# Hand-ordered FFN chunk loop: gate/up weight sums, splits, staging and down-weight sums issued at fixed points in program order

A Trainium2 kernel in Tile, reviewed for correctness before it was run.

## The reference

~~~python
import math, functools
import jax, jax.numpy as jnp
from jax import lax
import numpy as np
D_MODEL = 1024
BATCH = 1
SEQ = 1024
DEPTH = 1
DEC_BATCH = 8
DEC_SEQ = 4
PAST_LEN = 4096
PAGE_SIZE = 128
ATTN_WIDTH = D_MODEL // 2
HEAD_DIM = 64
N_HEADS = ATTN_WIDTH // HEAD_DIM
N_KV_HEADS = 2
GROUP = N_HEADS // N_KV_HEADS
KV_WIDTH = N_KV_HEADS * HEAD_DIM
WINDOW = 128
POOL_WIDTH = D_MODEL - ATTN_WIDTH
POOL_WINDOWS = (2, 4, 8, 16)
N_POOL_GROUPS = len(POOL_WINDOWS)
POOL_GROUP_WIDTH = POOL_WIDTH // N_POOL_GROUPS
POOL_STATE = max(POOL_WINDOWS) - 1
IN_WIDTH = ATTN_WIDTH + 2 * KV_WIDTH + POOL_WIDTH
MIX_WIDTH = ATTN_WIDTH + POOL_WIDTH
D_FF = ((8 * D_MODEL + 3 * 256 - 1) // (3 * 256)) * 256
PLE_DIM = 256
EPS = 1e-6
kernel_name = "hymba_pool_swa_sink_decoder_step"
def _rms(x, g):
    xf = x.astype(jnp.float32)
    y = xf * lax.rsqrt(jnp.mean(xf * xf, axis=-1, keepdims=True) + EPS)
    return (y * g.astype(jnp.float32)).astype(x.dtype)
def _sink_attention(q, k, v, mask, sinks):
    s = jnp.einsum('bnqhgd,bnkhd->bnhgqk', q, k).astype(jnp.float32) * (HEAD_DIM ** -0.5)
    s = jnp.where(mask[None, :, None, None], s, -jnp.inf)
    sink = sinks.astype(jnp.float32)[None, None, :, :, None, None]
    m = jnp.maximum(jnp.max(s, axis=-1, keepdims=True), sink)
    p = jnp.exp(s - m)
    denom = jnp.sum(p, axis=-1, keepdims=True) + jnp.exp(sink - m)
    w = (p / denom).astype(v.dtype)
    return jnp.einsum('bnhgqk,bnkhd->bnqhgd', w, v)
def _swa_prompt(q, k, v, sinks):
    B, S, _ = q.shape
    nb = S // WINDOW
    qb = q.reshape(B, nb, WINDOW, N_KV_HEADS, GROUP, HEAD_DIM)
    k = k.reshape(B, S, N_KV_HEADS, HEAD_DIM)
    v = v.reshape(B, S, N_KV_HEADS, HEAD_DIM)
    pad = jnp.zeros((B, WINDOW, N_KV_HEADS, HEAD_DIM), k.dtype)
    kp = jnp.concatenate([pad, k], axis=1)[:, :S]
    vp = jnp.concatenate([pad, v], axis=1)[:, :S]
    kb = jnp.concatenate([kp.reshape(B, nb, WINDOW, N_KV_HEADS, HEAD_DIM),
                          k.reshape(B, nb, WINDOW, N_KV_HEADS, HEAD_DIM)], axis=2)
    vb = jnp.concatenate([vp.reshape(B, nb, WINDOW, N_KV_HEADS, HEAD_DIM),
                          v.reshape(B, nb, WINDOW, N_KV_HEADS, HEAD_DIM)], axis=2)
    a = jnp.arange(WINDOW)[:, None]
    c = jnp.arange(2 * WINDOW)[None, :]
    d = a + WINDOW - c
    blk = jnp.arange(nb)[:, None, None]
    mask = (d >= 0)[None] & (d < WINDOW)[None] & (blk * WINDOW + c[None] - WINDOW >= 0)
    o = _sink_attention(qb, kb, vb, mask, sinks).reshape(B, S, ATTN_WIDTH)
    return o, k[:, -WINDOW:], v[:, -WINDOW:]
def _swa_sample(q, k, v, k_buf, v_buf, sinks):
    B, S, _ = q.shape
    qb = q.reshape(B, 1, S, N_KV_HEADS, GROUP, HEAD_DIM)
    k_ext = jnp.concatenate([k_buf, k.reshape(B, S, N_KV_HEADS, HEAD_DIM)], axis=1)
    v_ext = jnp.concatenate([v_buf, v.reshape(B, S, N_KV_HEADS, HEAD_DIM)], axis=1)
    j = jnp.arange(S)[:, None]
    c = jnp.arange(WINDOW + S)[None, :]
    d = j + WINDOW - c
    mask = ((d >= 0) & (d < WINDOW))[None]
    o = _sink_attention(qb, k_ext[:, None], v_ext[:, None], mask, sinks).reshape(B, S, ATTN_WIDTH)
    return o, k_ext[:, -WINDOW:], v_ext[:, -WINDOW:]
def _pool_mixer(u, prev, pos0, w_pool, pool_scale):
    B, S, C = u.shape
    P = prev.shape[1]
    ext = jnp.concatenate([prev, u], axis=1)
    cs = jnp.concatenate([jnp.zeros((B, 1, C), jnp.float32),
                          jnp.cumsum(ext.astype(jnp.float32), axis=1)], axis=1)
    pos = pos0 + jnp.arange(S)
    parts = []
    for g, w in enumerate(POOL_WINDOWS):
        sl = slice(g * POOL_GROUP_WIDTH, (g + 1) * POOL_GROUP_WIDTH)
        tot = cs[:, P + 1:P + 1 + S, sl] - cs[:, P + 1 - w:P + 1 - w + S, sl]
        cnt = jnp.minimum(w, pos + 1).astype(jnp.float32)
        parts.append(tot / cnt[None, :, None])
    mean = jnp.concatenate(parts, axis=-1)
    dlt = (mean - u.astype(jnp.float32)).astype(u.dtype).reshape(B, S, N_POOL_GROUPS, POOL_GROUP_WIDTH)
    y = jnp.einsum('bsgc,gcd->bsgd', dlt, w_pool).reshape(B, S, C) * pool_scale
    return y, ext[:, -POOL_STATE:]
def _layer(x, p, attn_fn, pool_prev, pos0, n_mix_pre, n_mix_post, n_ffn_pre, n_ffn_post,
           w_in, w_out, w_pool, pool_scale, w_gate, w_up, w_down, w_ple, w_ple_gate):
    h = _rms(x, n_mix_pre)
    z = h @ w_in
    q = z[..., :ATTN_WIDTH]
    k = z[..., ATTN_WIDTH:ATTN_WIDTH + KV_WIDTH]
    v = z[..., ATTN_WIDTH + KV_WIDTH:ATTN_WIDTH + 2 * KV_WIDTH]
    u = z[..., ATTN_WIDTH + 2 * KV_WIDTH:]
    a, k_state, v_state = attn_fn(q, k, v)
    m, pool_state = _pool_mixer(u, pool_prev, pos0, w_pool, pool_scale)
    mix = jnp.concatenate([a, m], axis=-1) @ w_out
    x = x + _rms(mix, n_mix_post)
    f = _rms(x, n_ffn_pre)
    f = (jax.nn.silu(f @ w_gate) * (f @ w_up)) @ w_down
    x = x + _rms(f, n_ffn_post)
    x = x + jax.nn.sigmoid(x @ w_ple_gate) * (p @ w_ple)
    return x, k_state, v_state, pool_state
def setup_inputs(seed: int = 0) -> dict:
    key = jax.random.key(seed)
    ks = jax.random.split(key, 24)
    f32 = jnp.float32
    def nrm(k, shape, scale):
        return jax.random.normal(k, shape, f32) * scale
    def gain(k, shape):
        return 1.0 + 0.1 * jax.random.normal(k, shape, f32)
    return {
        "x_prompt": nrm(ks[0], (BATCH, SEQ, D_MODEL), 1.0),
        "x_sample": nrm(ks[1], (DEC_BATCH, DEC_SEQ, D_MODEL), 1.0),
        "p_prompt": nrm(ks[2], (DEPTH, BATCH, SEQ, PLE_DIM), 1.0),
        "p_sample": nrm(ks[3], (DEPTH, DEC_BATCH, DEC_SEQ, PLE_DIM), 1.0),
        "cache_k": nrm(ks[4], (DEPTH, DEC_BATCH, WINDOW, N_KV_HEADS, HEAD_DIM), 1.0),
        "cache_v": nrm(ks[5], (DEPTH, DEC_BATCH, WINDOW, N_KV_HEADS, HEAD_DIM), 1.0),
        "state_pool": nrm(ks[6], (DEPTH, DEC_BATCH, POOL_STATE, POOL_WIDTH), 1.0),
        "norm_mix_pre": gain(ks[7], (DEPTH, D_MODEL)),
        "norm_mix_post": gain(ks[8], (DEPTH, D_MODEL)),
        "norm_ffn_pre": gain(ks[9], (DEPTH, D_MODEL)),
        "norm_ffn_post": gain(ks[10], (DEPTH, D_MODEL)),
        "w_in": nrm(ks[11], (DEPTH, D_MODEL, IN_WIDTH), D_MODEL ** -0.5),
        "w_out": nrm(ks[12], (DEPTH, MIX_WIDTH, D_MODEL), MIX_WIDTH ** -0.5),
        "attn_sinks": nrm(ks[13], (DEPTH, N_HEADS), 0.5),
        "w_pool": nrm(ks[14], (DEPTH, N_POOL_GROUPS, POOL_GROUP_WIDTH, POOL_GROUP_WIDTH), POOL_GROUP_WIDTH ** -0.5),
        "pool_scale": gain(ks[15], (DEPTH, POOL_WIDTH)),
        "w_gate": nrm(ks[16], (DEPTH, D_MODEL, D_FF), D_MODEL ** -0.5),
        "w_up": nrm(ks[17], (DEPTH, D_MODEL, D_FF), D_MODEL ** -0.5),
        "w_down": nrm(ks[18], (DEPTH, D_FF, D_MODEL), D_FF ** -0.5),
        "w_ple": nrm(ks[19], (DEPTH, PLE_DIM, D_MODEL), PLE_DIM ** -0.5),
        "w_ple_gate": nrm(ks[20], (DEPTH, D_MODEL, D_MODEL), D_MODEL ** -0.5),
    }
def reference(x_prompt, x_sample, p_prompt, p_sample, cache_k, cache_v, state_pool,
              norm_mix_pre, norm_mix_post, norm_ffn_pre, norm_ffn_post, w_in, w_out,
              attn_sinks, w_pool, pool_scale, w_gate, w_up, w_down, w_ple, w_ple_gate):
    yp = x_prompt
    ys = x_sample
    kp_l, vp_l, sp_l, ks_l, vs_l, ss_l = [], [], [], [], [], []
    pool_zero = jnp.zeros((x_prompt.shape[0], POOL_STATE, POOL_WIDTH), x_prompt.dtype)
    for i in range(DEPTH):
        lw = (norm_mix_pre[i], norm_mix_post[i], norm_ffn_pre[i], norm_ffn_post[i],
              w_in[i], w_out[i], w_pool[i], pool_scale[i], w_gate[i], w_up[i], w_down[i],
              w_ple[i], w_ple_gate[i])
        sinks = attn_sinks[i].reshape(N_KV_HEADS, GROUP)
        yp, kp, vp, sp = _layer(yp, p_prompt[i], functools.partial(_swa_prompt, sinks=sinks),
                                pool_zero, 0, *lw)
        attn_s = functools.partial(_swa_sample, k_buf=cache_k[i], v_buf=cache_v[i], sinks=sinks)
        ys, kss, vss, sss = _layer(ys, p_sample[i], attn_s, state_pool[i], PAST_LEN, *lw)
        kp_l.append(kp); vp_l.append(vp); sp_l.append(sp)
        ks_l.append(kss); vs_l.append(vss); ss_l.append(sss)
    k_prompt = jnp.stack(kp_l)
    v_prompt = jnp.stack(vp_l)
    pool_prompt = jnp.stack(sp_l)
    k_sample = jnp.stack(ks_l)
    v_sample = jnp.stack(vs_l)
    pool_sample = jnp.stack(ss_l)
    return (yp, ys, k_prompt, v_prompt, pool_prompt, k_sample, v_sample, pool_sample)
_drawn_inputs = setup_inputs
def setup_inputs(seed=0):
    import zlib
    import numpy as np
    out = dict(_drawn_inputs(seed))
    spreads = {}
    factors = {'attn_sinks': 8.0}
    for name, (base, spread) in spreads.items():
        noise = np.random.default_rng([zlib.crc32(name.encode()), seed]).standard_normal(out[name].shape)
        drawn = base * np.exp(spread * noise) if base else spread * noise
        out[name] = __import__('jax').numpy.asarray(drawn.astype(out[name].dtype))
    for name, factor in factors.items():
        out[name] = (out[name] * factor).astype(out[name].dtype)
    return out
~~~

## The kernel before

This version passed the check below.

Parts that the change does not touch are left out, as marked.

~~~python
from contextlib import ExitStack
import numpy as np
import concourse.bass as bass
import concourse.tile as tile
from concourse import mybir
from concourse._compat import with_exitstack
from concourse.masks import make_identity
F32 = mybir.dt.float32
F32R = mybir.dt.float32r
AF = mybir.ActivationFunctionType
ALU = mybir.AluOpType
AX = mybir.AxisListType
NOSYNC = mybir.DependencyInfo(mybir.DependencyClass.NoSync, mybir.DependencyReason.DATA)
P = 128
D = 1024
KC = D // P
SEQ = 1024
NDEC, DSEQ = 8, 4
T = SEQ + NDEC * DSEQ
G = 3
N = T // G
NS = (N,) * G
OFF = tuple(N * g for g in range(G + 1))
NX = N
TB = 3
WIN = 128
NB = SEQ // WIN
PW = (2, 4, 8, 16)
PST = 15
FFC = 22
SLAB = 2
NSLAB = FFC // SLAB
QN = T // 4
HN = 2 * QN
PITCH = 320
PARTS = {0: ((1, 0, 0, 352),), 1: ((0, 352, 0, 176), (1, 352, 176, 176)), 2: ((0, 0, 0, 352),)}
FIRST = 14
LOOK = 4
PLE = 256
EPS = 1e-6
NEG = -1.0e30
UPRE = 16
UEXT = PST + DSEQ
ULEN = UPRE + SEQ + NDEC * UEXT
W_PAIRS = 4
W_RAW = 3
ROWS = 11
WARM = 8
A_SLOTS = 28
@with_exitstack
def trunk_kernel(
# ... lines 52 to 59 left out
    w_gu,
    w_dn,
    w_pg,
    w_ple,
# ... lines 64 to 81 left out
):
    nc = tc.nc
    te, ve, se, ge = nc.tensor, nc.vector, nc.scalar, nc.gpsimd
    cpool = ctx.enter_context(tc.tile_pool(name="cpool", bufs=1))
    wpool = ctx.enter_context(tc.tile_pool(name="wpool", bufs=1))
    apool = ctx.enter_context(tc.tile_pool(name="apool", bufs=1))
    spool = ctx.enter_context(tc.tile_pool(name="spool", bufs=2))
    singles = ExitStack()
    psum = [singles.enter_context(tc.tile_pool(name="psum", bufs=8, space=bass.MemoryType.PSUM))]
    dpool = ctx.enter_context(tc.tile_pool(name="dpool", bufs=1, space=bass.MemoryType.DRAM))
# ... lines 92 to 95 left out
    def act_tile(shape, dt=F32, s="a"):
        return apool.tile(shape, dt, tag="a", bufs=A_SLOTS, name=nm(s))
    def half(g, dt=F32, s="h"):
        return act_tile([P, 4, NS[g]], dt, s)
    pinned = [False]
    def mt(out, src):
        ins = te.transpose(out, src, ident)
        if pinned[0]:
            tc.keep_in_program_order(ins)
    def mm(*args, **kw):
        ins = te.matmul(*args, **kw)
        if pinned[0]:
            tc.keep_in_program_order(ins)
    def pair():
        return psum[0].tile([P, 2, 512], F32, tag="p", name=nm("b"))
    def bank():
        return psum[0].tile([P, 512], F32, tag="b", name=nm("b"))
    def tmp(n, s="t", dt=F32):
        return spool.tile([P, n], dt, tag="row", bufs=ROWS, name=nm(s), padded_shape=[P, HN])
    def row(s="r"):
        return tmp(HN, s).rearrange("p (i n) -> p i n", n=QN)
    def runs(dt=F32, s="f"):
        return act_tile([P, 4, PITCH], dt, s)[:, :, :QN]
    def by_chunk(a):
        return a.rearrange("p (c i) n -> p c i n", i=2)
    def const(shape, src=None, s="c", dt=F32):
        t = cpool.tile(shape, dt, name=nm(s))
        if src is not None:
            nc.scalar.dma_start(t, src)
        return t
    gn = const([P, 4, KC], gains)
    psc, skp, skd = const([P, 4]), const([P, 8]), const([P, 2])
    ident = const([P, P])
    make_identity(nc, ident)
    ones = const([P, P])
    ge.memset(ones, 1.0)
    mean_r = const([P, P], dt=F32R)
    ge.tensor_scalar(mean_r, ones, 1.0 / D, None, op0=ALU.mult)
    epst = const([P, 1])
    ge.memset(epst, EPS)
    plan = []
    fixed = [False]
    def fix(ins):
        if fixed[0]:
            tc.keep_in_program_order(ins)
    def split(hi, lo, src):
        fix(se.copy(hi, src))
        fix(ve.tensor_tensor(lo, src, hi.bitcast(F32), op=ALU.subtract))
    raws, pairs = {}, {}
    in_a = set()
    queued = []
    def queue(ins):
        if queued and queued[0] is not None:
            tc.add_manual_dep(ins.ins, queued[0], NOSYNC, reason="order of loads")
        if queued:
            queued[0] = ins.ins.name
    def w_load(j):
        if j >= len(plan) or j in raws:
            return
        src, shape = plan[j]
        t = act_tile(shape) if j in in_a else wpool.tile(shape, F32, tag="wr", bufs=W_RAW, name=nm("wr"))
        queue(nc.sync.dma_start(t, src))
        raws[j] = t
    def w_tile(shape, s):
        return wpool.tile(shape, F32R, tag="wp", bufs=2 * W_PAIRS, name=nm(s))
    def w_split(j, home=None):
        if j >= len(plan) or j in pairs:
            return
        w_load(j)
        shape = plan[j][1]
        hi, lo = (home(shape, F32R) if home else w_tile(shape, s) for s in ("wh", "wl"))
        split(hi, lo, raws[j])
        pairs[j] = (hi, lo)
    def weights(j, ahead=W_PAIRS - 1):
        for i in range(j, j + ahead + 1):
            w_split(i)
            w_load(i + 1)
        return pairs[j]
    def add_plan(src, shape):
        plan.append((src, shape))
        return len(plan) - 1
    U0 = [add_plan(w_in[6 + c], [P, KC, P]) for c in range(4)]
    WK = add_plan(w_in[0], [P, KC, P])
    WV = add_plan(w_in[1], [P, KC, P])
    WQ = [add_plan(w_in[2 + c], [P, KC, P]) for c in range(4)]
    WOP = [add_plan(w_out_a[1, j], [P, 4, 256]) for j in range(2)]
    WOA, WO = [], []
    for _ in range(2):
        WOA.append([add_plan(w_out_a[0, j], [P, 4, 256]) for j in range(2)])
        WO.append([None] * 4 + [add_plan(w_out_b[m], [P, KC, P]) for m in range(4)])
    ITEMS = []
    def item(kind, *js):
        ITEMS.append((kind, js))
        return len(ITEMS) - 1
    def direct_item(src, shape):
        return item("direct", add_plan(src, shape))
    def row_plan(c, i):
        return add_plan(w_gu[c, i], [P, KC, P])
    AHEAD = [(c, (0,)) for c in range(FIRST)]
    AHEAD += [(c, (1,)) for c in range(FIRST)]
    AHEAD += [(c, (0, 1)) for c in range(FIRST, FFC)]
    WA = [item("direct", row_plan(c, 0)) for c, _ in AHEAD]
    WG = []
    for c in range(FFC):
        jg, ju = row_plan(c, 0), row_plan(c, 1)
        in_a.add(ju)
        WG.append((item("half", ju, 4), item("sums", jg, ju)))
    SETS = [list(range(i, min(i + 2, NSLAB))) for i in range(0, NSLAB, 2)]
    DOWN = ("P1", "P2", "S2", "S3", "P4", "S1", "S4")
    PLAIN = {"P1": "11", "P2": "12", "P4": "22"}
    DFORM = ("S3", "S1", "S2", "S4")
    OPERAND = {"P1": "B11", "P2": "B21", "P4": "T4", "S2": "T2", "S3": "T3", "S1": "T1", "S4": "B22"}
    WDN = {}
    down_d = [dpool.tile([P, len(ps), 4, 512], F32, name=nm("dd")) for ps in SETS]
    def down_quarter(q, e):
        ps = SETS[e]
        r, c = int(q[1]) - 1, int(q[0]) - 1
        return w_dn[ps[0] : ps[0] + len(ps), c, :, r, :].rearrange("s p n -> p s n")
    for k in DOWN:
        for e, ps in enumerate(SETS):
            if k in PLAIN:
                src = down_quarter(PLAIN[k], e)
            else:
                src = down_d[e][:, :, DFORM.index(k), :]
            WDN[k, e] = direct_item(src, [P, len(ps), 512])
    PAIRS = ((5, 4), (7, 6), (1, 0), (3, 2))
    FORMS = ("S2", "S4", "S3", "S1")
    LATE = ("S4", "S1", "S2", "S3", "P4")
    gate_d = [dpool.tile([P, 4, 2, 512], F32, name=nm("gd")) for _ in range(4)]
    WE, W1, W2 = {}, {}, {}
    for a, _ in PAIRS:
        if a in (5, 1):
            WE[a // 4] = direct_item(w_ple[a // 4], [P, 2, 512])
        j = add_plan(w_pg[a], [P, KC, P])
        W1[a] = [item("half", j, k) for k in (0, 4)]
    for k in LATE:
        for n, (a, b) in enumerate(PAIRS):
            if k == "P4":
                W2[k, a] = item("half", add_plan(w_pg[b][:, 4:8, :], [P, 4, P]), 0)
            else:
                W2[k, a] = item("loaded", gate_d[n][:, FORMS.index(k)])
    made = {}
    until = [WG[0][1] + 1]
    def plans(kind, js):
        return () if kind == "loaded" else js[:1] if kind == "half" else js
    def need(k, ahead=LOOK):
        for i in range(len(made), max(k + 1, min(k + ahead + 1, until[0]))):
            kind, js = ITEMS[i]
            if kind == "loaded":
                made[i] = w_tile([P, 2, 512], "wf")
                queue(nc.sync.dma_start(made[i].bitcast(F32), js[0]))
                continue
            for j in plans(kind, js):
                w_load(j)
            if kind == "direct":
                w_split(js[0], act_tile if i in WE.values() else None)
                made[i] = pairs[js[0]]
            elif kind == "half":
                t = w_tile([P, KC, P], "w2")
                made[i] = t[:, 0:4, :], t[:, 4:8, :]
                split(*made[i], raws[js[0]][:, js[1] : js[1] + 4, :])
            else:
                made[i] = w_sums(*(raws[j] for j in js))
            for kind, js in ITEMS[i + 1 : i + 3]:
                for j in plans(kind, js):
                    w_load(j)
        return made[k]
    now, dve = [0.0], [0.0]
    chains = []
    share = [0.6]
    def step(ch):
        try:
            load, wait = next(ch[0])
        except StopIteration:
            chains.remove(ch)
            return
        dve[0] = max(dve[0], now[0]) + load / share[0]
        ch[1] = dve[0] + wait
    def turn(n):
        now[0] += n
        for ch in [ch for ch in chains if ch[2]] or list(chains):
            while ch in chains and ch[1] <= now[0]:
                step(ch)
    def chain(steps, wait=0, alone=False):
        chains.append([steps, now[0] + wait, alone])
    def finish(ch_list):
        for ch in ch_list:
            for _ in ch[0]:
                pass
            chains.remove(ch)
    def gemm(ps, ops, start=True, stop=True, onto=False):
        last = len(ops) - 1
        kw = dict(skip_group_check=True) if onto else {}
        start = start and not onto
        for i, (wh, wl, xh, xl) in enumerate(ops):
            mm(ps, wh, xh, start=start and i == 0, stop=False, **kw)
            mm(ps, wh, xl, start=False, stop=False, **kw)
            mm(ps, wl, xh, start=False, stop=stop and i == last, **kw)
            turn(3 * ps.shape[-1] / N)
    def ops8(w, xs):
        wh, wl = w
        return [
            (wh[:, k, :], wl[:, k, :], xs[k // 4][0][:, k % 4, :], xs[k // 4][1][:, k % 4, :])
            for k in range(KC)
        ]
    ordered = [True]
    def order(ins):
        if ordered[0]:
            tc.keep_in_program_order(ins)
    summed = []
    def rstd_steps(acc, wait=8, refine=10):
        n = acc.shape[1]
        hl = [tmp(n, "hl", F32R) for _ in range(2)]
        order(se.copy(hl[0], acc))
        order(ve.tensor_tensor(hl[1], acc, hl[0].bitcast(F32), op=ALU.subtract))
        summed.append(n)
        yield 4, wait
        if n == HN:
            ps = pair()[:, :, :QN]
            two = [ps[:, i, :] for i in range(2)]
        else:
            ps = bank()[:, :n]
            two = [ps]
        m = n // len(two)
        for i, v in enumerate(two):
            for h in range(2):
                mm(v, mean_r, hl[h][:, i * m : (i + 1) * m], start=h == 0, stop=h == 1)
        sq, low = tmp(n, "sq"), tmp(n, "lw")
        def like_ps(a):
            return a.rearrange("p (i n) -> p i n", n=m) if len(two) > 1 else a
        order(se.activation(like_ps(acc), ps, AF.Abs_reciprocal_sqrt, bias=epst))
        order(se.activation(sq, acc, AF.Square))
        order(se.activation(low, acc, AF.Identity, scale=-0.5))
        yield 0, refine
        order(ve.scalar_tensor_tensor(like_ps(sq), ps, epst, like_ps(sq), op0=ALU.add, op1=ALU.mult))
        order(ve.scalar_tensor_tensor(acc, sq, 3.0, low, op0=ALU.subtract, op1=ALU.mult))
        return acc
    def acc_tile(g):
        return tmp(NS[g], "acc")
    def sum_halves(sqs, g, pin=lambda ins: ins):
        a, b = sqs
        add = pin(ve.tensor_tensor(a, a, b, op=ALU.add))
# ... lines 338 to 343 left out
    def bc4(r):
        return r.unsqueeze(1).to_broadcast([P, 4, r.shape[1]])
    def load(dst, src):
        tc.keep_in_program_order(nc.sync.dma_start(dst, src))
    tc.keep_in_program_order(se.activation(const([P, 1]), epst, AF.Abs_reciprocal_sqrt))
    warm = bank()
    for _ in range(WARM):
        te.matmul(warm[:, :P], ones, ones, start=True, stop=True)
    xr = {}
    def x_load(g, h, n=1):
        xr[g, h] = half(g, s="xr")
        for c in range(0, 4, 4 // n):
            cs = slice(c, c + 4 // n)
            k = slice(4 * h + c, 4 * h + c + 4 // n)
            load(xr[g, h][:, cs, :], x[:, k, OFF[g] : OFF[g + 1]])
    xs, acc1, r1 = [[None] * 2 for _ in range(G)], [None] * G, [None] * G
    def x_operand(g, h, behind=False):
        t = xr[g, h]
        hi, lo = half(g, F32R), half(g, F32R)
        for c in range(4):
            gc = gn[:, 0, 4 * h + c : 4 * h + c + 1]
# ... lines 365 to 375 left out
    def u_load(c, h):
        j = U0[c]
        if h == 0:
            shape = plan[j][1]
            raws[j] = act_tile(shape) if c == 3 else wpool.tile(shape, F32, tag="wr", bufs=W_RAW, name=nm("wr"))
# ... lines 381 to 415 left out
    wpl = wpool.tile([P, 4, P], F32, tag="wr", bufs=W_RAW, name="wpl")
# ... lines 417 to 560 left out
    QS = P + DSEQ
# ... lines 562 to 585 left out
    se.copy(vdec, ps[: NDEC * DSEQ, :P])
    def put(o, lo_tok, n):
        v = o[:, : 4 * n].rearrange("p (c t) -> p c t", t=n)
        at = lo_tok
# ... lines 590 to 600 left out
    def softmax(t, nh, scale, sk, nsk):
        mx = spool.tile([P, nh], F32, tag="mx", name=nm("mx"))
        ve.tensor_reduce(mx, t, axis=AX.X, op=ALU.max)
        nmx = spool.tile([P, nh], F32, tag="nmx", name=nm("nmx"))
        ve.scalar_tensor_tensor(nmx, mx, -scale, nsk, op0=ALU.mult, op1=ALU.min)
        es = spool.tile([P, nh], F32, tag="es", name=nm("es"))
        ve.tensor_tensor(es, sk, nmx, op=ALU.add)
        se.activation(es, es, AF.Exp)
        sm = spool.tile([P, nh], F32, tag="sm", name=nm("sm"))
# ... lines 610 to 651 left out
    def turned(b, t):
# ... lines 653 to 664 left out
        return ptx, pty
    def values(b, parts):
        ptx, pty = parts
        heads = [(slice(64 * kv, 64 * kv + 64), slice(4 * kv, 4 * kv + 4)) for kv in range(2)]
# ... lines 669 to 688 left out
    NK = WIN + NDEC * DSEQ
# ... lines 690 to 783 left out
    for a, b in zip(blocks, blocks[1:] + [None]):
# ... lines 785 to 789 left out
        t = t2
    filler(len(fill))
    nc.scalar.dma_start(pp_o, ppo)
    nc.scalar.dma_start(ps_o, pso)
# ... lines 794 to 799 left out
    for g in (2, 1, 0):
        for h in range(2):
            x1[g][h] = half(g, s="x1")
            nc.sync.dma_start(x1[g][h], x[:, 4 * h : 4 * h + 4, OFF[g] : OFF[g + 1]])
    x1d = [[dpool.tile([P, 4, HN], F32, name=nm("x1d")) for _ in range(2)] for _ in range(2)]
    raw = [[None] * 2 for _ in range(2)]
    fx, ready = {}, set()
    def ffn_steps(g):
        r = yield from rstd_steps(acc[g], refine=35 if g == 1 else 10)
        for yh, xh in zip(ys[g], x1[g]):
            ve.tensor_tensor(yh, yh, bc4(r), op=ALU.mult)
            ve.tensor_tensor(xh, xh, yh, op=ALU.add)
            se.activation(yh, xh, AF.Square)
# ... lines 813 to 817 left out
        for h in range(2):
            for b, to, lo, n in PARTS[g]:
                nc.sync.dma_start(x1d[b][h][:, :, to : to + n], x1[g][h][:, :, lo : lo + n])
            for c in range(4):
                k = 4 * h + c
                for b, to, lo, n in PARTS[g]:
                    if raw[b][h] is None:
                        raw[b][h] = [runs(s="fr") for _ in range(2)]
                    while n:
                        i, at = to // QN, to % QN
                        m = min(n, QN - at)
                        ve.scalar_tensor_tensor(
                            raw[b][h][c // 2][:, 2 * (c % 2) + i, at : at + m],
                            x1[g][h][:, c, lo : lo + m],
                            gn[:, 2, k : k + 1],
                            r[:, lo : lo + m],
                            op0=ALU.mult,
                            op1=ALU.mult,
                        )
                        to, lo, n = to + m, lo + m, n - m
            yield 18, 0
        if g:
            i = 2 - g
            for h in range(2):
                key = f"B{h + 1}1"
                if i == 0:
                    fx[key] = [[runs(F32R, "fh") for _ in range(2)] for _ in range(2)]
                for t in range(2):
                    split(*(by_chunk(x[t])[:, :, i, :] for x in (*fx[key], raw[0][h])))
                    yield 5, 0
                ready.add((key, i))
            return
        yield from sum_steps(fx, *raw)
    def sum_steps(to, first, second):
        (b11, b21), (b12, b22) = first, second
        def sums(out, a, b):
            for t in range(2):
                ve.tensor_tensor(out[t], a[t], b[t], op=ALU.subtract)
        def keep(key, src):
            to[key] = [[runs(F32R, "fh") for _ in range(2)] for _ in range(2)]
            for t in range(2):
                split(to[key][0][t], to[key][1][t], src[t])
        sums(b11, b12, b11)
        yield 16, 0
        sums(b12, b22, b12)
        yield 16, 0
        keep("B22", b22)
        yield 16, 0
        sums(b22, b22, b11)
        yield 16, 0
        sums(b21, b21, b22)
        yield 16, 0
        for key, src in (("T4", b21), ("T2", b22), ("T3", b12), ("T1", b11)):
            keep(key, src)
            yield 16, 0
    def operand(key, i=None):
        while (key not in fx) if i is None else ((key, i) not in ready):
            step(chains[0])
        return fx[key]
    pinned[0] = True
    chain(ffn_steps(2), 16, alone=True)
    for m in range(4):
        for g in (1, 0):
            out_attn(m, g)
    for m in range(4, KC):
        weights(WO[1][m], 0)
    for m in range(4, KC):
        out_proj(m, 1)
    chain(ffn_steps(1), 19, alone=True)
    for m in range(4, KC):
        out_proj(m, 0)
        need(0, m - 4)
    chain(ffn_steps(0), 19)
    share[0] = 0.6
    spilled = {}
    evens = []
    def stage(key, pair_, src):
        spilled[key, pair_] = dpool.tile([P, 2, QN], F32, name=nm("xd"))
        nc.sync.dma_start(spilled[key, pair_], src)
    def chunk_put(c, h0, h1):
        def sub(out, a, b):
            ve.tensor_tensor(out, a, b, op=ALU.subtract)
        pair_, slot = c // SLAB, c % SLAB
        if slot == 0:
            stage("B11", pair_, h0)
            t1 = row("t1")
            sub(t1, h1, h0)
            stage("T1", pair_, t1)
            evens[:] = t1, h1
            return
        t1, b12 = evens
        stage("B21", pair_, h0)
        stage("B22", pair_, h1)
        t2, t4 = row("t2"), row("t4")
        sub(t2, h1, t1)
        stage("T2", pair_, t2)
        sub(t4, h0, t2)
        stage("T4", pair_, t4)
        sub(b12, h1, b12)
        stage("T3", pair_, b12)
    def quarter_sums(a1, a2):
        a11, a12, a21, a22 = a1[:, 0:4, :], a1[:, 4:8, :], a2[:, 0:4, :], a2[:, 4:8, :]
        for out, a, b, op in (
            (a22, a21, a22, ALU.add),
            (a21, a11, a21, ALU.subtract),
            (a11, a22, a11, ALU.subtract),
            (a12, a12, a11, ALU.subtract),
        ):
            ge.tensor_tensor(out, a, b, op=op)
    def w_sums(a1, a2):
        quarter_sums(a1, a2)
        two = []
        for src in (a1, a2):
            hl = w_tile([P, KC, P], "sh"), w_tile([P, KC, P], "sl")
            split(*hl, src)
            two.append(hl)
        (s24, s31) = two
        return {"S2": quarter(s24, 0), "S4": quarter(s24, 1), "S3": quarter(s31, 0), "S1": quarter(s31, 1)}
    def ops4(w, x, i):
        at = [(k // 2, 2 * (k % 2) + i) for k in range(4)]
        return [
            (w[0][:, k, :], w[1][:, k, :], x[0][t][:, j, :], x[1][t][:, j, :]) for k, (t, j) in enumerate(at)
        ]
    def product(w, x, onto=None):
        ps = pair()[:, :, :QN] if onto is None else onto
        for i in range(2):
            gemm(ps[:, i, :], ops4(w, x, i), onto=onto is not None)
        return ps
    def add(out, a, b, op=ALU.add):
        ve.tensor_tensor(out, a, b, op=op)
    def quarter(w, h):
        return tuple(t[:, 4 * h : 4 * h + 4, :] for t in w)
    p_d = [dpool.tile([P, 2, 2, QN], F32, name=nm("pd")) for _ in range(FFC)]
    second = []
    lag = [0]
    def ahead(w, c, i):
        lag[0] += 1
        while len(second) > (4 if lag[0] < 5 else 1):
            second.pop(0)()
        wg = need(w)
        ps = bank()[:, :QN]
        gemm(ps, ops4(quarter(wg, 0), operand("B11", i), i))
        st = row("st")
        se.copy(st[:, 0, :], ps)
        def rest():
            gemm(ps, ops4(quarter(wg, 1), operand("B21", i), i), onto=True)
            se.copy(st[:, 1, :], ps)
            nc.sync.dma_start(p_d[c][:, :, i, :], st)
        second.append(rest)
    parts = {}
    def part_load(c):
        if c < FFC:
            parts[c] = act_tile([P, 2, 2, QN], s="p")
            nc.sync.dma_start(parts[c], p_d[c])
    sums = []
    def sums_on(n=1):
        if not sums:
            sums.append(down_sums())
        for _ in range(n):
            next(sums[0], None)
    unput = []
    def chunk_end():
        while unput:
            c, c11, c21, c22, c12 = unput.pop()
            add(c21, c21, c11, ALU.mult)
            se.activation(c12, c12, AF.Silu)
            add(c22, c22, c12, ALU.mult)
            chunk_put(c, c21, c22)
    def chunk(c):
        p = parts.pop(c)
        p1, c11 = p[:, 0], p[:, 1]
        ins = se.activation(c11, c11, AF.Silu)
        if c == 0:
            tc.keep_in_program_order(ins)
        half, sums = WG[c]
        s = need(sums)
        add(p1, p1, product(s["S2"], operand("T2")))
        u4 = row("u4")
        add(u4, p1, product(s["S4"], operand("B22")))
        chunk_end()
        part_load(c + 1)
        sums_on()
        u3 = row("u3")
        add(u3, p1, product(s["S3"], operand("T3")))
        c21 = row("c21")
        add(c21, u3, product(need(half), operand("T4")))
        p5 = product(s["S1"], operand("T1"))
        add(u3, u3, p5)
        add(u4, u4, p5)
        sums_on(1 + c % 2)
        unput.append((c, c11, c21, u3, u4))
        if c == FFC - 2:
            sums_on(4 * NSLAB)
        if c == FFC - 1:
            chunk_end()
    os_ = [[None] * 2 for _ in range(2)]
    x2 = [[None] * 2 for _ in range(2)]
    x2d = [[dpool.tile([P, 4, HN], F32, name=nm("x2d")) for _ in range(2)] for _ in range(2)]
    pls = [None] * 2
    acc3 = [None] * 2
    def by_row(a):
        return a.rearrange("p (i n) -> p i n", n=QN)
    def half_squares(o):
        sqs = [runs(s="sq") for _ in range(2)]
        for sq, y in zip(sqs, o):
            se.activation(sq, y, AF.Square)
        add(sqs[0], sqs[0], sqs[1])
# ... lines 1025 to 1028 left out
    def ple_operand(b):
        hi, lo = runs(F32R, "pl"), runs(F32R, "pl")
        for k in range(2):
            pr = row("pr")
            nc.sync.dma_start(pr, by_row(p[:, k, HN * b : HN * (b + 1)]))
            v = slice(2 * k, 2 * k + 2)
            split(hi[:, v, :], lo[:, v, :], pr)
        pls[b] = hi, lo
    def x2_load(b, h):
        x2[b][h] = [runs(s="x2") for _ in range(2)]
        for t in range(2):
            src = x1d[b][h][:, 2 * t : 2 * t + 2, :].rearrange("p c (i n) -> p (c i) n", n=QN)
            nc.sync.dma_start(x2[b][h][t], src)
    def x2_make(b, h, t, r):
        y, xt = os_[b][h][t], x2[b][h][t]
        for j in range(2):
            m = 4 * h + 2 * t + j
            v = y[:, 2 * j : 2 * j + 2, :]
            ve.scalar_tensor_tensor(v, v, gn[:, 3, m : m + 1], by_row(r), op0=ALU.mult, op1=ALU.mult)
        add(xt, xt, y)
        dst = x2d[b][h][:, 2 * t : 2 * t + 2, :].rearrange("p c (i n) -> p (c i) n", n=QN)
        nc.sync.dma_start(dst, xt)
    def operand_tiles(key):
        e7[key] = [[runs(F32R, "eh") for _ in range(2)] for _ in range(2)]
    def operand_split(key, t, src):
        split(e7[key][0][t], e7[key][1][t], src)
    def gate_sums(n):
        two = []
        for m in PAIRS[n]:
            t = act_tile([P, KC, P], s="ws")
            nc.sync.dma_start(t, w_pg[m])
            two.append(t)
        yield
        quarter_sums(*two)
        yield
        for j, t in enumerate(two):
            hl = [act_tile([P, 2, 512], F32R, "ws") for _ in range(2)]
            split(*hl, t.rearrange("p (f k) n -> p f (k n)", f=2))
            yield
            for h, v in enumerate(hl):
                nc.sync.dma_start(gate_d[n][:, 2 * j : 2 * j + 2, h, :], v.bitcast(F32))
            yield
    def down_sums():
        def slab(s):
            if s < NSLAB:
                for c in range(2):
                    t = act_tile([P, 2, 512], s="ds")
                    nc.sync.dma_start(t, w_dn[s, c])
                    held.append(t)
        held = []
        slab(0)
        for s in range(NSLAB):
            y, x = held
            del held[:]
            dst = down_d[s // 2][:, s % 2]
            for i, (out, a, b, op) in enumerate(
                (
                    (x[:, 1], x[:, 0], x[:, 1], ALU.add),
                    (x[:, 0], y[:, 0], x[:, 0], ALU.subtract),
                    (y[:, 0], x[:, 1], y[:, 0], ALU.subtract),
                    (y[:, 1], y[:, 1], y[:, 0], ALU.subtract),
                )
            ):
                ge.tensor_tensor(out, a, b, op=op)
                if i == 0:
                    slab(s + 1)
                yield
                if i == 2:
                    nc.sync.dma_start(dst[:, 0:2], x)
            nc.sync.dma_start(dst[:, 2:4], y)
    e7 = {}
    xops = {}
    got = []
    def x_get(upto):
        while len(got) <= min(upto, len(DOWN) * NSLAB - 1):
            n = len(got)
            got.append(n)
            k, c = DOWN[n // NSLAB], n % NSLAB
            t = runs(F32R, "xo")
            src = t[:, 2:4, :].bitcast(F32)
            queue(nc.sync.dma_start(src, spilled[OPERAND[k], c]))
            split(t[:, 0:2, :], t[:, 2:4, :], src)
            xops[n] = t
    def down(k, banks, onto=False, ends=None, order_=(0, 1, 2, 3), behind=None, far=6, groups=((0,), (1,), (2,), (3,), (4, 5))):
        n0 = DOWN.index(k) * NSLAB
        for es in groups:
            ops = []
            for e in es:
                for i, c in enumerate(SETS[e]):
                    x_get(n0 + c + far)
                wh, wl = need(WDN[k, e], 2)
                for i, c in enumerate(SETS[e]):
                    ops.append((c, wh[:, i, :], wl[:, i, :], xops.pop(n0 + c)))
            for j in order_:
                cols = slice(j * P, (j + 1) * P)
                if banks[j] is None:
                    banks[j] = pair()[:, :, :QN]
                for c, wh, wl, t in ops:
                    for q in range(2):
                        gemm(
                            banks[j][:, q, :],
                            [(wh[:, cols], wl[:, cols], t[:, q, :], t[:, 2 + q, :])],
                            c == 0,
                            c == NSLAB - 1,
                            onto=onto,
                        )
                if 5 in es:
                    ends(j, banks[j])
                if behind:
                    behind(es[0], j)
    def out_half():
        return [runs(s="o") for _ in range(2)]
    def at_j(o, j):
        return o[j // 2][:, 2 * (j % 2) : 2 * (j % 2) + 2, :]
    for w, (c, qs) in zip(WA, AHEAD):
        for i in qs:
            ahead(w, c, i)
    part_load(0)
    while second:
        second.pop(0)()
    until[0] = len(ITEMS)
    singles.close()
    psum[0] = ctx.enter_context(tc.tile_pool(name="pairs", bufs=4, space=bass.MemoryType.PSUM))
    for c in range(FFC):
        if c == FFC - 1:
            for n in range(4):
                x_get(n)
        chunk(c)
    share[0] = 0.5
    queued[:] = [None]
    gates_at = [0]
    gates = (x for n in range(4) for x in gate_sums(n))
    def gates_on(e, j):
        gates_at[0] += j == 3
        if j == 3 and gates_at[0] > 2:
            next(gates, None)
    def squares_end(o, b):
        def end(v):
            sq = row("sq")
            se.activation(sq, v, AF.Square)
            add(by_row(acc3[b]), by_row(acc3[b]), sq)
        return end
    u = out_half()
    banks = [None] * 4
    down("P1", banks, ends=lambda j, ps: se.copy(at_j(u, j), ps), behind=gates_on)
    os_[0][0] = c11 = out_half()
    down("P2", banks, onto=True, ends=lambda j, ps: se.copy(at_j(c11, j), ps), behind=gates_on)
    folded(0, half_squares(c11))
    down("S2", [None] * 4, ends=lambda j, ps: add(at_j(u, j), at_j(u, j), ps), behind=gates_on)
    u3 = out_half()
    down("S3", [None] * 4, ends=lambda j, ps: add(at_j(u3, j), at_j(u, j), ps), behind=gates_on)
    ple_operand(0)
    os_[0][1] = c21 = out_half()
    def c21_end(j, ps):
        v = at_j(c21, j)
        add(v, at_j(u3, j), ps)
        squares_end(c21, 0)(v)
    down("P4", [None] * 4, ends=c21_end, far=4, behind=gates_on)
    for _ in gates:
        pass
    for h in range(2):
        x2_load(0, h)
    norm = rstd_steps(acc3[0])
    se.activation(tmp(1), epst, AF.Abs_reciprocal_sqrt)
    ordered[0] = True
    next(norm)
    def alpha_steps(r):
        for h in range(2):
# ... lines 1197 to 1202 left out
    def norm_behind(e, j):
        if e == 0 and j == 1:
            next(norm)
        if e == 0 and j == 2:
            try:
                next(norm)
            except StopIteration as x:
                ordered[0] = False
                chain(alpha_steps(x.value), 0)
    def s1_end(j, ps):
        for o in (u3, u):
            add(at_j(o, j), at_j(o, j), ps)
    down("S1", [None] * 4, ends=s1_end, behind=norm_behind, far=4, groups=((0, 1), (2,), (3,), (4, 5)))
    os_[1] = [u, u3]
    folded(1, half_squares(u3))
    def u_end(j, ps):
        if chains:
# ... lines 1220 to 1222 left out
        squares_end(u, 1)(v)
    down("S4", [None] * 4, ends=u_end, far=4)
    def embed(w, m, b):
        ph, pl = pls[b]
        wh, wl = need(w, 2)
        cols = slice((m % 4) * P, (m % 4 + 1) * P)
        pp = pair()[:, :, :QN]
# ... lines 1230 to 1232 left out
    def x2_row(m, b):
        t = row("xm")
        nc.sync.dma_start(t, by_row(x2d[b][m // 4][:, m % 4, :]))
        return t
    WHOLE = ((slice(0, 2), slice(0, QN)),)
    PIECES = ((slice(0, 1), slice(0, QN)), (slice(1, 2), slice(0, QN // 2)), (slice(1, 2), slice(QN // 2, QN)))
    def ple_end(gate, xm, pp, m, b, pieces=WHOLE, onto=None):
        sg = row("sg")
        for at in pieces:
            at = (slice(None), *at)
            g = gate[at] if pieces is WHOLE else gate[at[1].start][:, at[2]].unsqueeze(1)
            if onto is not None:
                add(onto[at], onto[at], g)
                g = onto[at]
            se.activation(sg[at], g, AF.Sigmoid)
        for at in pieces:
            at = (slice(None), *at)
            add(sg[at], sg[at], pp[at], ALU.mult)
            add(sg[at], sg[at], xm[at])
            dst = by_row(y_o[:, m, HN * b : HN * (b + 1)])
            nc.sync.dma_start(dst[at], sg[at])
    def two_rows(s):
        t = runs(s=s)
        return t[:, 0:2, :], t[:, 2:4, :]
    def beta_steps():
        norm = rstd_steps(acc3[1])
        next(norm)
        yield
        next(norm)
# ... lines 1262 to 1371 left out
TOKENS = np.r_[2 * N : T, N : N + N // 2, 0:N, N + N // 2 : 2 * N]
_OUTS = [
# ... lines 1374 to 1424 left out
def kernel(**inputs):
# ... lines 1426 to 1429 left out
    for name, a in _layout(inputs).items():
        arrays[f"in_{name}_dram"] = a
        args.append(nc.dram_tensor(f"in_{name}_dram", a.shape, mybir.dt.from_np(a.dtype), kind="ExternalInput").ap())
    for name, shape in _OUTS:
        args.append(nc.dram_tensor(f"out_{name}_dram", shape, F32, kind="ExternalOutput").ap())
# ... lines 1435 to 1452 left out
~~~

## The change

The gate/up weight forms no longer pass through the generic `need` look-ahead. Each chunk loads raw weights two chunks ahead, forms the quarter sums one chunk ahead, and splits them between named products. Inside `chunk`, the loads, vector, scalar and GpSimd work and the staging DMAs are held in program order, so the tensor engine should find its operands ready. The second silu product and the spills of a chunk move to an earlier point in the next chunk. The first down-projection loads are placed just before the last chunk and the first splits inside it, and one `w_ple` pair moves to the weight slots.

~~~diff
--- before.py
+++ after.py
@@ -134,8 +134,13 @@
     epst = const([P, 1])
     ge.memset(epst, EPS)
     plan = []
     fixed = [False]
+    kept = [False]
+    def keep(ins):
+        if kept[0]:
+            tc.keep_in_program_order(ins)
+        return ins
     def fix(ins):
         if fixed[0]:
             tc.keep_in_program_order(ins)
     def split(hi, lo, src):
@@ -153,9 +158,9 @@
         if j >= len(plan) or j in raws:
             return
         src, shape = plan[j]
         t = act_tile(shape) if j in in_a else wpool.tile(shape, F32, tag="wr", bufs=W_RAW, name=nm("wr"))
-        queue(nc.sync.dma_start(t, src))
+        queue(keep(nc.sync.dma_start(t, src)))
         raws[j] = t
     def w_tile(shape, s):
         return wpool.tile(shape, F32R, tag="wp", bufs=2 * W_PAIRS, name=nm(s))
     def w_split(j, home=None):
@@ -198,9 +203,9 @@
     WG = []
     for c in range(FFC):
         jg, ju = row_plan(c, 0), row_plan(c, 1)
         in_a.add(ju)
-        WG.append((item("half", ju, 4), item("sums", jg, ju)))
+        WG.append((jg, ju))
     SETS = [list(range(i, min(i + 2, NSLAB))) for i in range(0, NSLAB, 2)]
     DOWN = ("P1", "P2", "S2", "S3", "P4", "S1", "S4")
     PLAIN = {"P1": "11", "P2": "12", "P4": "22"}
     DFORM = ("S3", "S1", "S2", "S4")
@@ -234,11 +239,16 @@
                 W2[k, a] = item("half", add_plan(w_pg[b][:, 4:8, :], [P, 4, P]), 0)
             else:
                 W2[k, a] = item("loaded", gate_d[n][:, FORMS.index(k)])
     made = {}
-    until = [WG[0][1] + 1]
+    until = [len(WA)]
     def plans(kind, js):
         return () if kind == "loaded" else js[:1] if kind == "half" else js
+    def half_tile(j, k):
+        t = w_tile([P, KC, P], "w2")
+        hl = t[:, 0:4, :], t[:, 4:8, :]
+        split(*hl, raws[j][:, k : k + 4, :])
+        return hl
     def need(k, ahead=LOOK):
         for i in range(len(made), max(k + 1, min(k + ahead + 1, until[0]))):
             kind, js = ITEMS[i]
             if kind == "loaded":
@@ -247,17 +257,13 @@
                 continue
             for j in plans(kind, js):
                 w_load(j)
             if kind == "direct":
-                w_split(js[0], act_tile if i in WE.values() else None)
+                w_split(js[0], act_tile if i == WE[1] else None)
                 made[i] = pairs[js[0]]
-            elif kind == "half":
-                t = w_tile([P, KC, P], "w2")
-                made[i] = t[:, 0:4, :], t[:, 4:8, :]
-                split(*made[i], raws[js[0]][:, js[1] : js[1] + 4, :])
             else:
-                made[i] = w_sums(*(raws[j] for j in js))
-            for kind, js in ITEMS[i + 1 : i + 3]:
+                made[i] = half_tile(*js)
+            for kind, js in ITEMS[i + 1 : min(i + 3, until[0])]:
                 for j in plans(kind, js):
                     w_load(j)
         return made[k]
     now, dve = [0.0], [0.0]
@@ -892,23 +898,25 @@
     spilled = {}
     evens = []
     def stage(key, pair_, src):
         spilled[key, pair_] = dpool.tile([P, 2, QN], F32, name=nm("xd"))
-        nc.sync.dma_start(spilled[key, pair_], src)
+        keep(nc.sync.dma_start(spilled[key, pair_], src))
     def chunk_put(c, h0, h1):
         def sub(out, a, b):
-            ve.tensor_tensor(out, a, b, op=ALU.subtract)
+            keep(ve.tensor_tensor(out, a, b, op=ALU.subtract))
         pair_, slot = c // SLAB, c % SLAB
         if slot == 0:
             stage("B11", pair_, h0)
+            yield
             t1 = row("t1")
             sub(t1, h1, h0)
             stage("T1", pair_, t1)
             evens[:] = t1, h1
             return
         t1, b12 = evens
         stage("B21", pair_, h0)
         stage("B22", pair_, h1)
+        yield
         t2, t4 = row("t2"), row("t4")
         sub(t2, h1, t1)
         stage("T2", pair_, t2)
         sub(t4, h0, t2)
@@ -922,18 +930,23 @@
             (a21, a11, a21, ALU.subtract),
             (a11, a22, a11, ALU.subtract),
             (a12, a12, a11, ALU.subtract),
         ):
-            ge.tensor_tensor(out, a, b, op=op)
-    def w_sums(a1, a2):
-        quarter_sums(a1, a2)
-        two = []
-        for src in (a1, a2):
+            keep(ge.tensor_tensor(out, a, b, op=op))
+    w_forms = {}
+    def w_raws(c):
+        if c < FFC:
+            for j in WG[c]:
+                w_load(j)
+    def w_half(c):
+        if c < FFC:
+            w_forms[c] = {"P4": half_tile(WG[c][1], 4)}
+    def w_split2(c, i):
+        if c < FFC:
             hl = w_tile([P, KC, P], "sh"), w_tile([P, KC, P], "sl")
-            split(*hl, src)
-            two.append(hl)
-        (s24, s31) = two
-        return {"S2": quarter(s24, 0), "S4": quarter(s24, 1), "S3": quarter(s31, 0), "S1": quarter(s31, 1)}
+            split(*hl, raws[WG[c][i]])
+            for h, k in enumerate((("S2", "S4"), ("S3", "S1"))[i]):
+                w_forms[c][k] = quarter(hl, h)
     def ops4(w, x, i):
         at = [(k // 2, 2 * (k % 2) + i) for k in range(4)]
         return [
             (w[0][:, k, :], w[1][:, k, :], x[0][t][:, j, :], x[1][t][:, j, :]) for k, (t, j) in enumerate(at)
@@ -943,9 +956,9 @@
         for i in range(2):
             gemm(ps[:, i, :], ops4(w, x, i), onto=onto is not None)
         return ps
     def add(out, a, b, op=ALU.add):
-        ve.tensor_tensor(out, a, b, op=op)
+        keep(ve.tensor_tensor(out, a, b, op=op))
     def quarter(w, h):
         return tuple(t[:, 4 * h : 4 * h + 4, :] for t in w)
     p_d = [dpool.tile([P, 2, 2, QN], F32, name=nm("pd")) for _ in range(FFC)]
     second = []
@@ -967,50 +980,69 @@
     parts = {}
     def part_load(c):
         if c < FFC:
             parts[c] = act_tile([P, 2, 2, QN], s="p")
-            nc.sync.dma_start(parts[c], p_d[c])
+            keep(nc.sync.dma_start(parts[c], p_d[c]))
     sums = []
     def sums_on(n=1):
         if not sums:
             sums.append(down_sums())
         for _ in range(n):
             next(sums[0], None)
     unput = []
-    def chunk_end():
-        while unput:
-            c, c11, c21, c22, c12 = unput.pop()
-            add(c21, c21, c11, ALU.mult)
-            se.activation(c12, c12, AF.Silu)
-            add(c22, c22, c12, ALU.mult)
-            chunk_put(c, c21, c22)
+    flow = {}
     def chunk(c):
+        kept[0] = fixed[0] = True
         p = parts.pop(c)
         p1, c11 = p[:, 0], p[:, 1]
-        ins = se.activation(c11, c11, AF.Silu)
-        if c == 0:
-            tc.keep_in_program_order(ins)
-        half, sums = WG[c]
-        s = need(sums)
-        add(p1, p1, product(s["S2"], operand("T2")))
+        w = w_forms.pop(c)
+        w_raws(c + 2)
+        part_load(c + 1)
+        if c + 1 < FFC:
+            quarter_sums(*(raws[j] for j in WG[c + 1]))
+        put = iter(())
+        if unput:
+            last, h0, h1, c12 = unput.pop()
+            keep(se.activation(c12, c12, AF.Silu))
+        keep(se.activation(c11, c11, AF.Silu))
+        s2 = product(w["S2"], operand("T2"))
+        if c:
+            add(h1, h1, c12, ALU.mult)
+            put = chunk_put(last, h0, h1)
+            next(put, None)
+        add(p1, p1, s2)
+        sums_on(2 + c % 2)
+        for _ in put:
+            pass
         u4 = row("u4")
-        add(u4, p1, product(s["S4"], operand("B22")))
-        chunk_end()
-        part_load(c + 1)
-        sums_on()
+        add(u4, p1, product(w["S4"], operand("B22")))
         u3 = row("u3")
-        add(u3, p1, product(s["S3"], operand("T3")))
-        c21 = row("c21")
-        add(c21, u3, product(need(half), operand("T4")))
-        p5 = product(s["S1"], operand("T1"))
-        add(u3, u3, p5)
-        add(u4, u4, p5)
-        sums_on(1 + c % 2)
-        unput.append((c, c11, c21, u3, u4))
+        add(u3, p1, product(w["S3"], operand("T3")))
         if c == FFC - 2:
             sums_on(4 * NSLAB)
         if c == FFC - 1:
-            chunk_end()
+            need(WDN["P1", 0], 0)
+        w_split2(c + 1, 0)
+        c21 = row("c21")
+        add(c21, u3, product(w["P4"], operand("T4")))
+        add(c21, c21, c11, ALU.mult)
+        if c == FFC - 1:
+            for n in range(2):
+                x_split(n)
+        w_split2(c + 1, 1)
+        w_half(c + 2)
+        if c == FFC - 1:
+            x_split(2)
+        p5 = product(w["S1"], operand("T1"))
+        add(u3, u3, p5)
+        add(u4, u4, p5)
+        unput.append((c, c21, u3, u4))
+        if c == FFC - 1:
+            keep(se.activation(u4, u4, AF.Silu))
+            add(u3, u3, u4, ALU.mult)
+            for _ in chunk_put(c, c21, u3):
+                pass
+        kept[0] = fixed[0] = False
     os_ = [[None] * 2 for _ in range(2)]
     x2 = [[None] * 2 for _ in range(2)]
     x2d = [[dpool.tile([P, 4, HN], F32, name=nm("x2d")) for _ in range(2)] for _ in range(2)]
     pls = [None] * 2
@@ -1072,9 +1104,9 @@
         def slab(s):
             if s < NSLAB:
                 for c in range(2):
                     t = act_tile([P, 2, 512], s="ds")
-                    nc.sync.dma_start(t, w_dn[s, c])
+                    keep(nc.sync.dma_start(t, w_dn[s, c]))
                     held.append(t)
         held = []
         slab(0)
         for s in range(NSLAB):
@@ -1088,27 +1120,33 @@
                     (y[:, 0], x[:, 1], y[:, 0], ALU.subtract),
                     (y[:, 1], y[:, 1], y[:, 0], ALU.subtract),
                 )
             ):
-                ge.tensor_tensor(out, a, b, op=op)
+                keep(ge.tensor_tensor(out, a, b, op=op))
                 if i == 0:
                     slab(s + 1)
                 yield
                 if i == 2:
-                    nc.sync.dma_start(dst[:, 0:2], x)
-            nc.sync.dma_start(dst[:, 2:4], y)
+                    keep(nc.sync.dma_start(dst[:, 0:2], x))
+            keep(nc.sync.dma_start(dst[:, 2:4], y))
     e7 = {}
     xops = {}
-    got = []
+    got, halved = {}, set()
     def x_get(upto):
-        while len(got) <= min(upto, len(DOWN) * NSLAB - 1):
-            n = len(got)
-            got.append(n)
+        for n in range(len(DOWN) * NSLAB):
+            if n <= upto:
+                x_load(n)
+                x_split(n)
+    def x_load(n):
+        if n not in got:
             k, c = DOWN[n // NSLAB], n % NSLAB
-            t = runs(F32R, "xo")
-            src = t[:, 2:4, :].bitcast(F32)
-            queue(nc.sync.dma_start(src, spilled[OPERAND[k], c]))
-            split(t[:, 0:2, :], t[:, 2:4, :], src)
+            got[n] = runs(F32R, "xo")
+            queue(keep(nc.sync.dma_start(got[n][:, 2:4, :].bitcast(F32), spilled[OPERAND[k], c])))
+    def x_split(n):
+        if n not in halved:
+            t = got[n]
+            halved.add(n)
+            split(t[:, 0:2, :], t[:, 2:4, :], t[:, 2:4, :].bitcast(F32))
             xops[n] = t
     def down(k, banks, onto=False, ends=None, order_=(0, 1, 2, 3), behind=None, far=6, groups=((0,), (1,), (2,), (3,), (4, 5))):
         n0 = DOWN.index(k) * NSLAB
         for es in groups:
@@ -1139,21 +1177,32 @@
     def out_half():
         return [runs(s="o") for _ in range(2)]
     def at_j(o, j):
         return o[j // 2][:, 2 * (j % 2) : 2 * (j % 2) + 2, :]
-    for w, (c, qs) in zip(WA, AHEAD):
+    for n, (w, (c, qs)) in enumerate(zip(WA, AHEAD)):
         for i in qs:
             ahead(w, c, i)
+        if n == len(WA) - 4:
+            w_raws(0)
+        if n == len(WA) - 3:
+            w_half(0)
+            quarter_sums(*(raws[j] for j in WG[0]))
+        if n == len(WA) - 2:
+            w_raws(1)
+    w_split2(0, 0)
     part_load(0)
     while second:
         second.pop(0)()
-    until[0] = len(ITEMS)
+    w_split2(0, 1)
+    w_half(1)
     singles.close()
     psum[0] = ctx.enter_context(tc.tile_pool(name="pairs", bufs=4, space=bass.MemoryType.PSUM))
     for c in range(FFC):
         if c == FFC - 1:
-            for n in range(4):
-                x_get(n)
+            until[0] = len(ITEMS)
+            w_load(plans(*ITEMS[WDN["P1", 0]])[0])
+            for n in range(6):
+                x_load(n)
         chunk(c)
     share[0] = 0.5
     queued[:] = [None]
     gates_at = [0]
~~~

## The check

The check is the build for the chip, then a run in the instruction-level simulator with its race detector on. The run must end, and the outputs must be finite and agree with the reference within bounds. The ways it can end:

A. it passes
B. a data race: two accesses to the same memory (SBUF, PSUM or DRAM) that nothing orders, a PSUM bank conflict among them
C. a semaphore race: a wait that different increments can meet, or an increment or clear that is not ordered with a wait and can change what the wait sees
D. deadlock or hang: instructions wait on each other for ever, whether the build finds the cycle, the simulator stops, or the run times out
E. NaN or inf turns up in an output or on the way
F. wrong values: finite, but they differ from the reference by more than the check allows
G. a read of memory that was never written or still holds another tile's data, or an access out of bounds
H. the build refuses the kernel: no space, an operand or instruction that the hardware rules do not allow, or a check of the builder such as low-precision accumulation
I. the chip stops the program with an error

## The review, before the run

The main risk is deadlock. `kept[0] = fixed[0] = True` turns loose work into ordered work, so an ordered first write must not wait for a slot that only later code frees. If every slot count fits when read in program order, each constraint points from earlier to later code and no cycle can form.

**`wp`, 8 slots.**
- Chunk c opens with P4, two `sh`/`sl` pairs and the next chunk's P4 tile: 6.
- S2 and S4 free a pair: 4. `w_split2(c + 1, 0)`: 6. The P4 product frees one: 5.
- `w_split2(c + 1, 1)`: 7. `w_half(c + 2)`: 8. S1 frees two: 6.
- The peak is exactly 8, and it fits. In the last chunk `need(WDN["P1", 0], 0)` arrives with 3 live, making 5.

**`wr`, 3 slots.** `jg` of c is last read by `w_split2(c, 0)` in chunk c-1. After `w_raws(c + 2)`, two are live. In chunk 21 the P1 raw and the two looked-ahead raws make at most 3.

**`a`, 28 slots.** This is the place that deserves the least trust.
- T1, T2, T3, T4 and B22 hold 5 × 4 = 20, leaving 8.
- After `w_raws(c + 2)` and `part_load(c + 1)`, two `ju` and two `parts` tiles are live: 4.
- `down_sums` holds two slabs of two: 4. The total is 28, with no spare.
- `slab(s + 1)` runs in the resume that has already issued `dst[:, 2:4]` for slab s-1, so a third slab is never live in code order. `2 + c % 2` gives at most 3 resumes per chunk against 4 per slab.
- `ju` of c+1 and `parts` of c are finished within chunk c, before the next chunk's loads.
- The 45 resumes needed are over well before chunk 20.
- Before chunk 21: 20 + one `parts` + six `xo` = 27.
- A long-lived `a` tile in the omitted code would break this. None is visible.

**Entry from the `ahead` phase.** B11, B21 and the five operands together fill `a`, so `ju` loads of this entry may have to wait for B11. They are not ordered there, and all of `WA` has been made by then (`until` is 36, LOOK is 4). The B11 and B21 products therefore need nothing queued behind those loads.

**Rows, 11 slots.** The worst case is an even chunk: `h0`, `h1`, `t1`, `b12`, `t2`, `t4` plus `u4`, `u3`, `c21` = 9.

**PSUM.** Products still use four pair buffers, consumed in the order produced. The `singles.close()` handover is unchanged.

**In-place hazards.** `half_tile(WG[c][1], 4)` must read the raw a22 before `quarter_sums` overwrites it. `w_half(0)` precedes the first sums. Later, `w_half(c + 2)` runs in chunk c and its sums run in chunk c+1. Tile sees both accesses and orders them.

**Forms.** a1 gives S2/S4 and a2 gives S3/S1, as in the removed `w_sums`. `w_forms[c]` is created by `w_half` before either `w_split2(c, …)`.

**Generator.** `chunk_put` is advanced once and then drained, so every stage is issued. The last chunk drains its own put explicitly. For c = 0, `if c:` guards the unset `h1`. The products and silu arithmetic match the old version.

**Item numbering.** `need` uses `len(made)` as its next index. The WG items are gone from `ITEMS`, so `WDN["P1", 0]` is index 36, which is `len(WA)`.

**`x_load`/`x_split`.** `got` and `halved` prevent repeats. `xops[n]` is set before `down` pops it. The early loads read B11 pairs 0–5, staged by chunk 11.

**`WE[0]` in `wp`.** Two slots are held through the gate phase, and in the `LATE` loop the item in use with five looked-ahead one-slot items makes 8 of 8. That work is not under `kept`. Part of this phase is omitted, so some doubt remains.

**Races and uninitialised reads.** All new accesses go through tracked tiles. The ordering calls remove no dependency. DRAM spills are written before they are read in code.

Chances: A 0.79, B 0.02, C 0.01, D 0.11, E 0.01, F 0.02, G 0.02, H 0.02, I 0.00.

Forecast: A

## The result

The version passed the check. It also gave the right result on a Trainium2 chip.

## Why

The change fixes more work in program order inside `chunk`. As far as the printed code shows, it holds because each slot request there is covered by releases that stand earlier in the code. The passing run confirms the outcome; the counts below come from reading the code.

**Weight slots, `wp`, 8.** A chunk opens with 6 live tiles (the last with 5). The pair for S2 and S4 ends before `w_split2(c + 1, 0)`, so the count goes to 4 and back to 6. The P4 product leaves 5, `w_split2(c + 1, 1)` makes 7 and `w_half(c + 2)` makes 8. Had the last two calls stood before the P4 product, 9 tiles would have wanted 8 slots, and a kept split would have relied on a release later in the code (not run).

**Raw slots, `wr`, 3.** Two raws of the chunk phase live at once, those of c+1 and c+2. The new bound `ITEMS[i + 1 : min(i + 3, until[0])]` matters here. With `until = [len(WA)]` it keeps the last `WA` items from loading the first down raws early. Without it, two of those would sit in `wr` through the chunk phase, and four raws would want three slots (not run).

**Activation slots, `a`, 28.** Five operands take 20, two `ju` tiles 2, two `parts` 2, two slabs of the down sums 4: exactly 28. The multiply `add(c21, c21, c11, ALU.mult)` now stands in the same chunk, so `parts` of c ends there. Left in the next chunk, as before, it would now come after that chunk's own `part_load`, which has moved to the chunk's head, and would keep a third `parts` tile alive: 29 (not run).

**Entry from the `ahead` phase.** Seven operands of four tiles fill `a`, so `ju` loads of this entry may have to wait for B11 to end. `w_half(0)` comes at `n == len(WA) - 3`. By `n == len(WA) - 5`, `need` with `LOOK = 4` has made every `WA` item. So no `WA` weight tile stands behind the `w_half(0)` tile in `wp`. Placed some trips earlier, later `WA` tiles would queue behind the `w_half(0)` tile, and if its `ju` load waited for B11, B11 would in turn wait for the products of those `WA` items (not run).

**In-place sums.** P4 needs the raw fourth quarter of the up weights, and `quarter_sums` overwrites it. `w_half(0)` stands before the first sums. Afterwards `w_half(c + 2)` runs in chunk c and the sums for c+2 run at the head of chunk c+1. Swapped, the product would have used a sum as the raw quarter and given finite wrong values (not run).

**Values.** The tuple `(c, c21, u3, u4)` is unpacked as `last, h0, h1, c12`, so Silu still falls on u4 and its product on u3. The forms map as in the removed `w_sums`: the first raw gives S2 and S4, the second S3 and S1.

**Helpers.** `keep` ends in `return ins`, which `queue` needs once `queued[:] = [None]` is set. The helper of the same name inside `sum_steps` is local to it. `x_load(n)` rebinds the name of the early `x_load(g, h, n=1)`; that is safe only if every early call is traced before the rebinding.

**Not settled.** No run with a part left out is shown. The exact reach of `tc.keep_in_program_order` across engines is not printed, so it is open which of these slips would deadlock and which would only wait. How the omitted gate code uses `WE[0]` in `wp` cannot be read here.

## On a chip

A simulator pass alone does not settle the chip's own result. Here the stated chip result settles that this version came out right on a Trainium2 chip; whether it does so on every run rests on nothing shown.

## The review in hindsight

The forecast was right. The deciding step was "If every slot count fits when read in program order, each constraint points from earlier to later code and no cycle can form", followed by real counts that reached exactly 8 for `wp` and exactly 28 for `a`. The entry argument, that all of `WA` is made before `w_raws(0)`, closed a place where an unordered load could have blocked the weight tiles.

There were gaps. The `wr` count took it for granted that no down raw arrives early; the line that ensures this, `min(i + 3, until[0])`, was not cited. The rebinding of `x_load` and the need for `keep` to return its instruction went unmentioned. The row figure of 9 is only an upper bound: the loop `for _ in put:` drains the put before `u4` is taken, so fewer rows live together in code order.

## What to carry to other kernels

When loose work is pinned to program order, recount every tag in code order at each request, and check that the releases it relies on stand earlier in the code. Look hardest at counts that come out exactly full, and at look-ahead loaders that can put a long-lived tile into a small pool; here a bound on the look-ahead and an earlier last read keep the counts within the pools. Where sums are done in place, check that every reader of the raw data stands before them on every trip, the first included.
